# A change to a kernel

A Trainium2 kernel in raw Bass. Each change is traced through the code before it is run; then its result is given, and at the end why.

## The inputs

From the reference program:

~~~python
D_MODEL = 1024
BATCH = 1
SEQ = 128
DEPTH = 2
DEC_BATCH = 1
DEC_SEQ = 512
PAST_LEN = 128
GRID_W = 64
GLA_HEADS = 4
GLA_DK = 128
GLA_DV = 256
GLA_LOWRANK = 16
GLA_TAU = 16.0
GLA_CHUNK = 64
FNET_GROUPS = 4
FNET_DG = 128
PEER_HEADS = 8
PEER_NKEYS = 128
PEER_DQ = 256
PEER_TOPK = 16
PEER_EXPERTS = PEER_NKEYS * PEER_NKEYS
PEER_BLOCK = 128
ROPE_THETA = 10000.0
EPS = 1e-6
QK_W = GLA_HEADS * GLA_DK
V_W = GLA_HEADS * GLA_DV
F_W = FNET_GROUPS * FNET_DG
IN_W = 2 * QK_W + 2 * V_W + 2 * GLA_LOWRANK + F_W + 2 * D_MODEL
kernel_name = "hybrid_gla_fnet_peer_diffusion_step"
_drawn_inputs = setup_inputs
def setup_inputs(seed: int = 0) -> dict:
    key = jax.random.key(seed)
    ks = jax.random.split(key, 24)
    f32 = jnp.float32
    nrm = lambda k, shape, s: jax.random.normal(k, shape, f32) * s
    D = D_MODEL
    return {
        "x_prompt": nrm(ks[0], (BATCH, SEQ, D), 1.0),
        "x_sample": nrm(ks[1], (DEC_BATCH, DEC_SEQ, D), 1.0),
        "state_gla": nrm(ks[2], (DEC_BATCH, DEPTH, 2, GLA_HEADS, GLA_DK, GLA_DV), 2.0),
        "c": nrm(ks[3], (DEC_BATCH, D), 1.0),
        "c_ctx": nrm(ks[4], (D,), 1.0),
        "w_mod": nrm(ks[5], (DEPTH, D, 6 * D), 0.5 * D ** -0.5),
        "b_mod": nrm(ks[6], (DEPTH, 6 * D), 0.02),
        "norm1": 1.0 + nrm(ks[7], (DEPTH, D), 0.02),
        "w_in": nrm(ks[8], (DEPTH, D, IN_W), D ** -0.5),
        "w_af": nrm(ks[9], (DEPTH, GLA_LOWRANK, QK_W), GLA_LOWRANK ** -0.5),
        "b_af": nrm(ks[10], (DEPTH, QK_W), 0.1),
        "w_ab": nrm(ks[11], (DEPTH, GLA_LOWRANK, QK_W), GLA_LOWRANK ** -0.5),
        "b_ab": nrm(ks[12], (DEPTH, QK_W), 0.1),
        "gla_norm": 1.0 + nrm(ks[13], (DEPTH, V_W), 0.02),
        "w_gla_out": nrm(ks[14], (DEPTH, V_W, D), V_W ** -0.5),
        "w_four_out": nrm(ks[15], (DEPTH, F_W, D), F_W ** -0.5),
        "w_out": nrm(ks[16], (DEPTH, D, D), D ** -0.5),
        "norm2": 1.0 + nrm(ks[17], (DEPTH, D), 0.02),
        "w_query": nrm(ks[18], (DEPTH, D, PEER_HEADS * PEER_DQ), D ** -0.5),
        "sub_keys": nrm(ks[19], (DEPTH, PEER_HEADS, 2, PEER_NKEYS, PEER_DQ // 2), (PEER_DQ // 2) ** -0.5),
        "expert_u": nrm(ks[20], (DEPTH, PEER_EXPERTS, D), D ** -0.5),
        "expert_v": nrm(ks[21], (DEPTH, PEER_EXPERTS, D), 1.0),
        "final_norm": 1.0 + nrm(ks[22], (D,), 0.02),
    }
def setup_inputs(seed=0):
    import zlib
    import numpy as np
    out = dict(_drawn_inputs(seed))
    spreads = {}
    factors = {'state_gla': 2.973, 'gla_norm': 3.782, 'final_norm': 2.822}
    for name, (base, spread) in spreads.items():
        noise = np.random.default_rng([zlib.crc32(name.encode()), seed]).standard_normal(out[name].shape)
        drawn = base * np.exp(spread * noise) if base else spread * noise
        out[name] = __import__('jax').numpy.asarray(drawn.astype(out[name].dtype))
    for name, factor in factors.items():
        out[name] = (out[name] * factor).astype(out[name].dtype)
    return out
~~~

## The kernel

This version passes the check below. Parts that the changes do not touch are left out, as marked.

~~~python
from contextlib import ExitStack
import concourse.bass as bass
import numpy as np
from concourse import mybir
F32 = mybir.dt.float32
U32 = mybir.dt.uint32
ALU = mybir.AluOpType
ACT = mybir.ActivationFunctionType
AX_X = mybir.AxisListType.X
P = 128
D = 1024
KC = D // P
DEPTH = 2
TP, TS = 128, 512
T = TP + TS
CTX, LAT = 0, 1
N = (TP, TS)
NT = (TP // P, TS // P)
COLS = (slice(0, TP), slice(TP, T))
GRID_W = 64
# ... lines 21 to 28 left out
PH = 8
HH = PH // 2
NKEYS = 128
TOPK = 16
# ... lines 33 to 36 left out
PICKS = PH * TOPK
# ... lines 38 to 42 left out
GS = 4
U_RING, V_RING = (4, 6), (4, 4)
LAG = 2 * GS
# ... lines 46 to 57 left out
SLOTS = 4
WCOLS = 256
SLOT = KC * WCOLS * 4
MODS = 6 * D // WCOLS
MOD_FIRST = 4
MOD_RING = 3
def fill_order():
    order = []
    for l in range(DEPTH):
        for s in (CTX, LAT):
# ... lines 68 to 75 left out
            order += [("z", l, s, z, i) for z in range(KC) for i in range(4)]
            order += [("out", l, s, c) for c in range(KC)]
            order += [("query", l, s, h) for h in range(PH)]
# ... lines 79 to 85 stand in the diff
    for n, what in enumerate(FILLS):
        loads[n % SLOTS] += 1
        values.append(16 * loads[n % SLOTS])
    return values
FILL_VALUE = fill_values()
def constants():
# ... lines 92 to 102 left out
    row, col = tok // GRID_W, tok % GRID_W
# ... lines 104 to 118 left out
    lat = np.stack([np.cos(a5), -np.sin(a5)], 1) / np.sqrt(TS)
    lat = lat.reshape(4, P, 2, TS).transpose(1, 0, 2, 3).reshape(P, -1)
    ctx = np.stack([np.cos(a), -np.sin(a)], 1).reshape(P, -1) / np.sqrt(TP)
# ... lines 122 to 124 left out
def weave(*programs):
    waiting = []
    for n, program in enumerate(programs):
        at = next(program, None)
        if at is not None:
            waiting.append((at, n, program))
    while waiting:
        first = min(waiting, key=lambda w: w[:2])
        waiting.remove(first)
        at = next(first[2], None)
        if at is not None:
            waiting.append((max(at, first[0]), first[1], first[2]))
def clock(start, pace):
    return lambda x: start + pace * x
HEAD_US = 92.0
# ... lines 140 to 146 stand in the diff
    return LAT_AT + LAT_PLACE * p
def query_us(h, j):
    return 17.0 * h if h < LATE_HEADS else LATE_US + LATE_PACE * (2 * (h - LATE_HEADS) + j)
# ... lines 150 to 157 left out
def exp_group(u):
    first, pace = unit_piece(u)
    return -int(-(first + pace * PIECES[UNITS[LAT][u][2]][1] - 6.0) // GS) + 1
# ... lines 161 to 168 stand in the diff
def laid_out(inputs):
    f = {name: np.asarray(a) for name, a in inputs.items()}
    def chunks(w, width):
        l, rows, columns = w.shape
# ... lines 173 to 199 left out
def build(nc, x_prompt, x_sample, vectors, w_mod_first, w_mod_turned, cond_rows, w_qk, w_v, w_r, w_lr, w_u, w_zg, w_zf, w_gla_out, w_four_out, w_out,
# ... lines 201 to 204 left out
    def place(name, shape, dt=F32, at=None):
        n = int(np.prod(shape[1:])) * 4
        off = cursor[0] if at is None else at[0]
        t = nc.alloc_sbuf_tensor_at(name, shape, dt, offset=off)
        nxt = (off + n + 31) & ~31
        if at is None:
            cursor[0] = nxt
        else:
            at[0] = nxt
        return t
    cst = place("cst", [P, C_W])
    xT = place("xT", [P, KC, T])
    hT = place("hT", [P, KC, T])
# ... lines 218 to 229 left out
    wts_ctx = place("wts_ctx", [P, NT[CTX], PICKS])
    idx_ctx = place("idx_ctx", [P, NT[CTX], PICKS], U32)
    slots_at = cursor[0]
    zone = slots_at + SLOTS * SLOT
    end = nc.sbuf_usable_end
    slot, raw8, raw4 = [], [], []
    for i in range(SLOTS):
        at = slots_at + i * SLOT
# ... lines 238 to 240 left out
    def mix_area(s):
# ... lines 242 to 271 left out
        a.table = place(f"table_{tag}", [P, TABLE_W[s]], at=[zone + 48 * n])
        a.mT = place(f"mT_{tag}", [P, KC, n], at=[zone + 16 * n])
        a.end = zone + area_end
        return a
# ... lines 276 to 282 stand in the diff
        a.top = place(f"top_{tag}", [P, HH, 2, TOPK], at=at)
        a.ti = place(f"ti_{tag}", [P, HH, 2, TOPK], U32, at=at)
        a.tif = place(f"tif_{tag}", [P, 2, HH, TOPK], at=at)
        a.cand = place(f"cand_{tag}", [P, HH, NCAND], at=at)
        a.best = place(f"best_{tag}", [P, HH, TOPK], at=at)
        a.sel = place(f"sel_{tag}", [P, HH, TOPK], U32, at=at)
        a.parts_int = place(f"parts_int_{tag}", [P, 4, HH, TOPK], U32, at=at)
        a.parts = place(f"parts_{tag}", [P, 4, HH, TOPK], at=at)
        a.place_no = place(f"place_no_{tag}", [P, HH, TOPK], at=at)
        a.step = place(f"step_{tag}", [P, 2, HH, TOPK], at=at)
        a.rank_ab = place(f"rank_ab_{tag}", [P, 2, HH, TOPK], at=at)
        a.keyf = place(f"keyf_{tag}", [P, 2, HH, TOPK], at=at)
        a.bsum = place(f"bsum_{tag}", [P, HH], at=at)
        q = at if queries_at is None else queries_at
        a.qry = [place(f"qry{i}_{tag}", [P, 2, N[s]], at=q) for i in range(2)]
        a.skT = [place(f"skT{i}_{tag}", [P, 2, P], at=q) for i in range(2)]
        return a
    e = [area[LAT].end]
    choosing = [e[0]]
    peer = [peer_area(CTX, choosing, None)]
    peer[CTX].u = [place(f"ubuf{i}_ctx", [P, D], at=e) for i in range(U_RING[CTX])]
    peer[CTX].v = [place(f"vbuf{i}_ctx", [P, D], at=e) for i in range(V_RING[CTX])]
    acc = place("acc", [P, D], at=e)
    assert e[0] <= end, (e[0], end)
    m_at = [zone + 69632]
    crow = place("crow", [P, 2, D], at=m_at)
    modw = [place("modw0", [P, 2, D], at=m_at)]
    assert m_at[0] == area[LAT].end
    m_at = [choosing[0]]
    products = place("products", [P, D], at=m_at)
    modw.append(place("modw1", [P, 2, D], at=m_at))
# ... lines 314 to 320 stand in the diff
    assert q[0] <= area[CTX].end
    out_nat = [place(f"out_nat{t}", [P, D], at=[area[CTX].end + t * PH * 2 * P * 4]) for t in range(NT[LAT])]
    peer[LAT].wts = place("wts_lat", [P, NT[LAT], PICKS], at=e)
    peer[LAT].idx = place("idx_lat", [P, NT[LAT], PICKS], U32, at=e)
    xnat0 = place("xnat0", [P, KC, P], at=e)
    peer[LAT].u = [place(f"ubuf{i}_lat", [P, D], at=e) for i in range(U_RING[LAT])]
# ... lines 327 to 332 stand in the diff
    cos, sin = cst[:, C_COS:C_COS + TS], cst[:, C_SIN:C_SIN + TS]
    mask = [cst[:, C_MF:C_MF + 128].bitcast(U32), cst[:, C_MB:C_MB + 128].bitcast(U32)]
    reset = cst[:, C_RESET:C_RESET + TS]
    cdsd = cst[:, C_CDSD:C_CDSD + 256]
    with ExitStack() as ctx:
        pair = [ctx.enter_context(nc.psum_tensor(f"pair{i}", [P, D], F32)) for i in range(4)]
        ps = [pair[i // 2][:, (i % 2) * 512:(i % 2 + 1) * 512] for i in range(8)]
# ... lines 340 to 355 left out
        def sem(name):
            return ctx.enter_context(nc.semaphore(name))
# ... lines 358 to 360 left out
        s_skey = [sem(f"subkeys{i}_loaded") for i in range(2)]
        s_gu = [[sem(f"u_rows{i}_of{s}_gathered") for i in range(U_RING[s])] for s in range(2)]
        s_gv = [[sem(f"v_rows{i}_of{s}_gathered") for i in range(V_RING[s])] for s in range(2)]
        s_new, s_y = sem("new_state_stored"), sem("y_stored")
        s_set = sem("constants_set")
# ... lines 366 to 371 stand in the diff
        s_rs = [sem(f"rstd_of{s}") for s in range(2)]
        s_h = [sem(f"h_ready_of{s}") for s in range(2)]
# ... lines 374 to 386 left out
        s_x1 = [sem(f"x_mixed_of{s}") for s in range(2)]
        s_qm, s_qc, s_sm, s_sc = sem("query_mm"), sem("query_copied"), sem("score_mm"), sem("scores_copied")
        s_d, s_e, s_idx = sem("best_minus_max"), sem("best_exp"), sem("experts_chosen")
        s_xn, s_xnc = sem("x_natural"), sem("x_natural_copied")
        s_dot, s_gel, s_coef, s_diag = sem("dots_done"), sem("gelu_done"), sem("coef_ready"), sem("diagonals_ready")
        s_pv = [sem("ctx_v_rows_added"), sem("lat_v_rows_added")]
        s_on2 = sem("expert_out_copied")
        s_ot = [sem(f"expert_out_turned_of{s}") for s in range(2)]
        s_xu = [sem(f"tile_updated_of{s}") for s in range(2)]
# ... lines 396 to 398 left out
        def hold(eng, semaphore, value):
            if value > 0:
                eng.wait_ge(semaphore, value)
                eng.sem_inc(s_passed, 1)
        def need(eng, semaphore, value):
            if value > 0:
                eng.wait_ge(semaphore, value)
# ... lines 406 to 426 left out
        def tile_no(l, s, t):
            return l * NT[s] + t
# ... lines 429 to 450 left out
        def _(sp):
# ... lines 452 to 454 left out
            for f, what in enumerate(FILLS):
# ... lines 456 to 467 left out
                if kind == "qk":
# ... lines 469 to 472 left out
                    if h == 0:
                        sp.dma_start(area[s].wlr[:, :, :], w_lr[l, 0]).then_inc(s_wlr, 16)
# ... lines 475 to 486 left out
                elif kind == "z":
# ... lines 488 to 490 left out
                    if z == 0 and i == 3:
# ... lines 492 to 494 left out
                        sp.dma_start(area[s].table[:, :], fourier[:, TABLE_AT[s]:TABLE_AT[s] + TABLE_W[s]]).then_inc(s_table, 16)
# ... lines 496 to 500 left out
            sp.dma_start(y_prompt, hT[:, :, COLS[CTX]]).then_inc(s_y, 16)
            for k in range(0, KC, 2):
                hold(sp, s_h[LAT], 2 * DEPTH * KC + k + 2)
                sp.dma_start(y_sample[:, k:k + 2, :], hT[:, k:k + 2, COLS[LAT]]).then_inc(s_y, 16)
            hold(sp, s_y, 16 * (1 + KC // 2))
# ... lines 506 to 520 stand in the diff
                for p in range(p_end + lag):
                    if p < p_end:
# ... lines 523 to 528 stand in the diff
                            hold(pool, s_dot, place_of(l, s) + p - ring_u + 1)
                        pool.indirect_dma_start(peer[s].u[n % ring_u][:, :], None, u_rows, bass.IndirectOffsetOnAxis(
                            ap=index[:, p // PICKS, p % PICKS:p % PICKS + 1], axis=0)).then_inc(s_gu[s][n % ring_u], 16)
                    p -= lag
                    if p >= 0:
                        n = ring_no(l, s, p)
                        if p >= ring_v:
                            hold(pool, s_pv[s], n - ring_v + 1)
                        pool.indirect_dma_start(peer[s].v[n % ring_v][:, :], None, v_rows, bass.IndirectOffsetOnAxis(
# ... lines 538 to 548 stand in the diff
        def _(pe):
            def mm(out, lhsT, rhs, first, last):
                return pe.matmul(out, lhsT, rhs, start=first, stop=last)
# ... lines 552 to 562 left out
            def modulation(j):
                if j > 0:
                    turn_row(j - 1)
                pe.wait_ge(*loaded(("mod", j)))
                w = slot[slot_of(("mod", j))]
                for k in range(KC):
                    last = mm(ps[1][0:2, 0:WCOLS], scond[:, k, :], w[:, k, :], k == 0, k == KC - 1)
                last.then_inc(s_mod, 1)
            def mix(l, s, at):
                n, nt, b, a, i0 = N[s], NT[s], bank[s], area[s], 2 * l + s
                hs = [hT[:, k, COLS[s]] for k in range(KC)]
                half = lambda ap, j: ap[:, j * n:(j + 1) * n]
                yield at(-35.0)
                if s == CTX and l > 0:
                    pe.wait_ge(s_xnc, l * (NT[0] + NT[1]))
                need(pe, s_x1[1 - s], (l + s) * KC)
                if s == CTX and l > 0:
                    pe.wait_ge(s_sc, 2 * (2 * l) * PH)
# ... lines 581 to 730 left out
                for chunk in range(KC):
                    yield at(OUT_US + OUT_C_US * chunk)
                    pe.wait_ge(*loaded(("out", l, s, chunk)))
                    if chunk >= nb:
                        pe.wait_ge(s_x1[s], l * KC + chunk - nb + 1)
# ... lines 736 to 744 left out
                pe.wait_ge(s_x1[s], l * KC + KC)
# ... lines 746 to 748 left out
            def keys_loaded(l, s, h):
                pe.wait_ge(s_skey[h % 2], 16 * ((2 * l + s) * (PH // 2) + h // 2 + 1))
            def turn_x(l, s, t, dst):
                at = COLS[s].start + t * P
                for k in range(KC):
                    last = pe.transpose(dst[:, k * P:(k + 1) * P], hT[:, k, at:at + P], ident)
                last.then_inc(s_xn, 1)
            def turn_out(l, s, t, half, source):
                for k in range(4 * half, 4 * half + 4):
# ... lines 758 to 773 stand in the diff
                        need(pe, s_xu[LAT], 2 * tile_no(l, LAT, 0))
                    pe.wait_ge(*loaded(("query", l, s, h)))
                    w = slot[slot_of(("query", l, s, h))]
                    for j in range(2):
# ... lines 778 to 797 stand in the diff
                s, p1, n0 = LAT, peer[LAT], (2 * l + LAT) * PH
                def scores(h):
                    pe.wait_ge(s_qc, 2 * (n0 + h + 1))
# ... lines 801 to 808 left out
                def natural(t):
                    turn_x(l, s, t, pair[3 if t % 2 == 0 else 0])
                x0 = l * (NT[0] + NT[1]) + NT[0]
                for h in range(PH):
                    for j in range(2):
                        yield query_us(h, j)
                        if h == 0 and j == 0:
                            pe.wait_ge(s_x1[LAT], (l + 1) * KC)
# ... lines 817 to 819 left out
                        if h >= 1:
                            pe.wait_ge(s_qc, 2 * (n0 + h - 1) + j + 1)
                        else:
                            pe.wait_ge(s_xu[CTX], 2 * (l + 1))
# ... lines 824 to 843 left out
            def latent_sums(l):
                s, p1 = LAT, peer[LAT]
                groups = NT[s] * PICKS // GS
                per_tile = PICKS // GS
                for n in range(groups):
                    yield lat_added(n)
                    t = n // per_tile
                    if n == 0:
                        pe.wait_ge(s_x1[LAT], (l + 1) * KC)
                    if n % per_tile == 0 and t >= 1:
                        pe.wait_ge(s_on2, tile_no(l, s, t))
                    pe.wait_ge(s_diag, l * groups + n + 1)
                    for j in range(GS):
# ... lines 857 to 862 left out
                        last.then_inc(s_pv[s], 1)
                    if n % per_tile in (0, 4) and t >= 1:
                        half = n % per_tile // 4
                        if half:
                            pe.wait_ge(s_xu[s], 2 * tile_no(l, s, t - 1) + 1)
# ... lines 868 to 870 left out
                for half in range(2):
                    yield lat_added(groups) + 4.0 * half
                    t = NT[s] - 1
                    pe.wait_ge(s_on2, tile_no(l, s, t) + 1)
                    pe.wait_ge(s_xu[s], 2 * tile_no(l, s, t) + half)
                    turn_out(l, s, t, half, out_nat[t])
            def last_norm(s, at):
                yield at(0.0)
                pe.wait_ge(s_xnc, DEPTH * (NT[0] + NT[1]))
# ... lines 880 to 882 left out
            pe.wait_ge(s_cond, 1)
            for j in range(MOD_FIRST):
# ... lines 885 to 893 stand in the diff
        def _(act):
            def af(out, in_, fn, **kw):
                return nc.scalar.activation(out, in_, fn, **kw)
            def squares(s, chunk_ready, after_chunk=None):
                for k in range(KC):
                    if chunk_ready is not None:
                        need(act, s_x1[s] if chunk_ready[0] == 1 else s_x2[s], chunk_ready[1] + k + 1)
                    af(hT[:, k, COLS[s]], xT[:, k, COLS[s]], ACT.Square).then_inc(s_sq[s], 1)
                    if after_chunk is not None:
                        after_chunk(k)
            def rstd(s, norm_no, source):
# ... lines 905 to 908 left out
                af(rs[:, :], rs[:, :], ACT.Exp, scale=-0.5).then_inc(s_rs[s], 1)
            def mix(l, s, at):
# ... lines 911 to 928 left out
                af(a.lrT[:, :], b.lr, ACT.Copy).then_inc(s_lrT, 1)
                def copy_query(it):
                    act.wait_ge(s_qk, it + 1)
                    af(a.qk[:, 0, :], b.A[:, 0:n], ACT.Copy, scale=float(P) ** -0.5).then_inc(s_q, 1)
# ... lines 933 to 995 left out
                for i in range(2 * nt):
                    act.wait_ge(s_f1, f0 + i + 1)
                    af(a.ab[:, i // 2, 2 * (i % 2):2 * (i % 2) + 2, :, :], b.all[i % nb], ACT.Copy).then_inc(s_f1c, 1)
# ... lines 999 to 1019 left out
                for k in range(KC):
                    yield at(OUT_US + OUT_C_US * k + 6.5)
                    act.wait_ge(s_x1[s], l * KC + k + 1)
                    af(hT[:, k, COLS[s]], xT[:, k, COLS[s]], ACT.Square).then_inc(s_sq[s], 1)
                yield at(NORM2_US + 7.0)
                rstd(s, 2 * l + 1, b.ss)
            def natural(l, s, t, source, dst):
                act.wait_ge(s_xn, l * (NT[0] + NT[1]) + s * NT[0] + t + 1)
                af(dst, source[:, :].rearrange("p (k n) -> p k n", k=KC), ACT.Copy).then_inc(s_xnc, 1)
            def in_place(s, t):
                at = COLS[s].start + t * P
                return hT[:, :, at:at + P]
# ... lines 1032 to 1063 stand in the diff
                def score_copies(h):
                    for q in range(2):
                        act.wait_ge(s_sm, 2 * (n0 + h) + q + 1)
                        af(p1.sc[:, 2 * q:2 * q + 2, h, :, :], ps[4 + q][:, :].rearrange("p (t j n) -> p t j n", t=2, j=2), ACT.Copy).then_inc(s_sc, 1)
                for h in range(PH):
                    for j in range(2):
                        yield 17.0 * h + 7.0 + 7.0 * j if h < LATE_HEADS else query_us(h, j) + 7.5
                        if j == 0:
                            need(act, s_sm, 2 * (n0 + h - 1) if h >= 2 else 0)
                        act.wait_ge(s_qm, 2 * (n0 + h) + j + 1)
                        af(p1.qry[h % 2][:, j, :], ps[j][:, :], ACT.Copy).then_inc(s_qc, 1)
                    if 1 <= h < LATE_HEADS:
                        yield score_us(h - 1) + 2.0
                        score_copies(h - 1)
                    if h == PART:
                        yield natural_us(0) + 2.5
                        natural(l, s, 0, pair[3], xnat0[:, :, :])
                    if h == LATE_HEADS - 1:
                        yield LAT_CHOOSE + LAT_CHOOSE_PACE * (PIECES[PART][1] + 1)
                        exps(l, s, 0)
                    if h >= LATE_HEADS - 1:
                        yield score_us(h) + 2.0
                        score_copies(h)
                for t in range(1, NT[s]):
                    yield natural_us(t) + 2.0
                    natural(l, s, t, pair[3 if t % 2 == 0 else 0], in_place(s, t))
            def latent_sums(l):
                s = LAT
                groups, per_tile = NT[s] * PICKS // GS, PICKS // GS
                for n in range(groups):
                    t = n // per_tile
                    yield lat_place(GS * n + GS) + 0.3
                    gelu(l, s, n)
                    yield lat_place(GS * n + 6) + 0.2
                    act.wait_ge(s_coef, l * groups + n + 1)
                    if n >= 2:
                        act.wait_ge(s_pv[s], l * NT[s] * PICKS + (n - 1) * GS)
                    for j in range(GS):
                        last = af(diag[n % 2][:, j, :], ident, ACT.Copy, scale=coef[n % 3][:, j:j + 1])
                    last.then_inc(s_diag, 1)
                    if n in EXP_AFTER:
                        exps(l, s, EXP_AFTER[n])
                    if n % per_tile == per_tile - 1:
# ... lines 1107 to 1112 stand in the diff
                yield at(10.0)
                rstd(s, 2 * DEPTH, ps[4][:, 0:N[s]])
            act.wait_ge(s_set, 1)
            act.wait_ge(s_cols, 16)
            af(scond[:, :, 0], cols0[:, 8:16], ACT.Exp, scale=-1.0)
            af(scond[:, :, 1], cols0[:, 0:8], ACT.Exp, scale=-1.0).then_inc(s_econd, 1)
            act.wait_ge(s_crow, 16)
            af(csig[:, :, :], crow[:, :, :], ACT.Exp, scale=-1.0).then_inc(s_csig, 1)
            for j in range(MOD_FIRST):
                act.wait_ge(s_mod, j + 1)
# ... lines 1123 to 1131 stand in the diff
        @block.vector
        def _(dve):
            v = nc.vector
            tt, ts, stt = v.tensor_tensor, v.tensor_scalar, v.scalar_tensor_tensor
# ... lines 1136 to 1150 left out
            def norm_scale(l, a):
                dve.drain()
                stt(nscale[l][:, a, :, :], modT[l][:, 8 + 24 * a:16 + 24 * a, :], 1.0,
                    cols[l][:, 48 + 8 * a:56 + 8 * a].unsqueeze(2).to_broadcast([P, KC, 2]), ALU.add, ALU.mult)
# ... lines 1155 to 1166 stand in the diff
                    if j % 8 == 7:
                        first = 0 if (l, j) != (0, 7) else 2 * MOD_FIRST
                        chunks = slice(2 * j - 14 + first, 2 * j + 2)
                        dve.drain()
                        tt(modT[l][:, chunks, :], modT[l][:, chunks, :],
# ... lines 1172 to 1177 stand in the diff
                        yield at(2.0 * n + i)
                        mod_rows(m, i)
            def mix(l, s, at):
# ... lines 1181 to 1276 left out
                for z in range(KC):
# ... lines 1278 to 1284 left out
                    tt(a.mT[:, z, :], a.sg[0][:, :], a.sg[1][:, :], ALU.add).then_inc(s_mg, 1)
                for chunk in range(KC):
                    yield at(OUT_US + OUT_C_US * chunk + 6.0)
                    dve.wait_ge(s_out, z_no(l, s, chunk) + 1)
                    stt(xT[:, chunk, c], b.all[(4 * KC + chunk) % nb][:, 0:n], modT[l][:, 16 + chunk, s:s + 1], xT[:, chunk, c],
                        ALU.mult, ALU.add).then_inc(s_x1[s], 1)
# ... lines 1291 to 1297 stand in the diff
                sc = a.sc[:, t, h0:h0 + nh, :, :]
                count = iter(range(100))
# ... lines 1300 to 1373 left out
                dve.wait_ge(s_e, unit_no(l, s) + u + 1)
# ... lines 1375 to 1378 left out
                tt(a.wts[:, t, own].rearrange("p (h k) -> p h k", k=TOPK), a.best[:, hs, :],
                   a.bsum[:, hs].unsqueeze(2).to_broadcast([P, nh, TOPK]), ALU.mult).then_inc(s_idx, 1)
                dve.drain()
            def dot(l, s, p, x):
# ... lines 1383 to 1386 left out
                v.tensor_tensor_reduce(rows_of, x, rows_of, 1.0, 0.0, ALU.mult, ALU.add,
                                       araw[n % 3][:, p % GS:p % GS + 1]).then_inc(s_dot, 1)
            def coefficients(l, s, n):
                t, g = n // (PICKS // GS), n % (PICKS // GS)
                dve.wait_ge(s_gel, place_of(l, s) // GS + n + 1)
                return tt(coef[n % 3][:, :], gel[n % 3][:, :], peer[s].wts[:, t, g * GS:(g + 1) * GS], ALU.mult)
            def natural(s, t):
                at = COLS[s].start + t * P
                return hT[:, :, at:at + P]
            def update(l, s, t, half):
                dve.wait_ge(s_ot[s], 2 * tile_no(l, s, t) + half + 1)
                at = slice(COLS[s].start + t * P, COLS[s].start + (t + 1) * P)
                for k in range(4 * half, 4 * half + 4):
                    last = stt(xT[:, k, at], ps[0][:, (k % 4) * P:(k % 4 + 1) * P], modT[l][:, 40 + k, s:s + 1], xT[:, k, at],
                               ALU.mult, ALU.add)
                    if t == NT[s] - 1 and k < 4 * half + 3:
                        last.then_inc(s_x2[s], 1)
                last.then_inc(s_xu[s], 1)
# ... lines 1405 to 1416 stand in the diff
                        dot(l, s, p, natural(s, 0))
                    q = p - LAG
                    if q >= 0:
                        n, j, r = q // GS, q % GS, ring_no(l, s, q)
                        if j == 0:
                            coefficients(l, s, n)
                        dve.drain()
                        dve.wait_ge(s_gv[s][r % V_RING[s]], gathered(V_RING[s], r))
                        row = peer[s].v[r % V_RING[s]][:, :]
                        if q == 0:
                            last = ts(acc[:, :], row, coef[n % 3][:, j:j + 1], None, ALU.mult)
                        else:
# ... lines 1429 to 1435 stand in the diff
                yield from choose(l, s, 0, clock(LAT_CHOOSE, LAT_CHOOSE_PACE))
                picking, due = iter(()), None
                for p in range(NT[s] * PICKS):
                    t = p // PICKS
                    if p in UNIT_AT[s]:
                        picking, u = iter(()), UNIT_AT[s][p] + 1
                        if u < len(UNITS[s]):
                            first, pace = unit_piece(u)
# ... lines 1444 to 1446 left out
                    if p % PICKS == 0:
                        dve.wait_ge(s_xnc, l * (NT[0] + NT[1]) + NT[0] + t + 1)
# ... lines 1449 to 1458 left out
                coefficients(l, s, groups - 1).then_inc(s_coef, 1)
# ... lines 1460 to 1471 left out
            ts(scond[:, :, :], scond[:, :, :], 1.0, None, ALU.add)
            dve.drain()
            v.reciprocal(scond[:, :, :], scond[:, :, :])
# ... lines 1475 to 1487 stand in the diff
                        dve.wait_ge(s_mt, MOD_FIRST)
                        n = 4 * MOD_FIRST
# ... lines 1490 to 1500 stand in the diff
def kernel(**inputs):
    import concourse.bacc as _bacc
    from concourse.bass_utils import run_bass_kernel_spmd as _run
# ... lines 1504 to 1514 left out
~~~

## The check

Each version is built for the chip and then run in the instruction-level simulator with its race detector on. The run must end, and the outputs must be finite and agree with the reference within bounds. A version can fail by a data race, a semaphore race, a deadlock, NaN or inf, wrong values, a read of memory that it has not written, or a refusal by the build. The simulator fills memory that was never written with NaN and refuses most reads of bytes that still belong to an earlier tile. The race detector takes semaphore waits and drains, with what follows from them, as order. Queue order serves between TensorE's matmuls and transposes, except in the row-tile case below; on another engine it does not order a compute instruction's write after an earlier compute instruction's read, whatever the distance. It also counts as data races, when nothing orders them, two engines on one PSUM bank and 32-partition quadrant, reads included; two matmuls from different row tiles of one tiling mode into one bank and quadrant; and two Pool instructions in which different Q7 cores both read or both write the same 16 partitions, the cores being counted from each operand's start partition. A wait on an engine's compute instruction covers its earlier compute instructions. Most reads of SBUF or PSUM bytes last written under another tensor's name are refused, padding included.

## Change 1, to the kernel above

~~~diff
--- before.py
+++ after.py
@@ -79,7 +79,7 @@
     return order
 FILLS = fill_order()
 MOD_ROWS = [(l, j) for l in range(DEPTH) for j in range(MODS) if l > 0 or j >= MOD_FIRST]
-MOD_EARLY, MOD_UNDER_CTX = MODS // 3 - MOD_FIRST, 36
+MOD_EARLY, MOD_UNDER_CTX, MOD_BEFORE_QUERIES = MODS // 3 - MOD_FIRST, 28, 36
 FILL = {what: n for n, what in enumerate(FILLS)}
 def fill_values():
     loads, values = SLOTS * [0], []
@@ -140,7 +140,8 @@
 FOURIER_US, MERGE_US, MERGE_Z_US, OUT_US, OUT_C_US, NORM2_US = 384.0, 412.0, 20.0, 574.0, 6.0, 624.0
 def head_us(h):
     return 16.0 + HEAD_US * h
-CTX_PLACE, CTX_AT, CTX_CHOOSE = 3.4, 195.0, 60.0
+CTX_AT, CTX_BEND, CTX_PLACE, CTX_PLACE_LATE, CTX_CHOOSE, CTX_CHOOSE_PACE = (195.0, 30.0), 480.0, (4.4, 6.0), (2.3, 2.3), 60.0, 3.0
+CTX_HEAD = 8.0
 LAT_PLACE, LAT_AT, LAT_CHOOSE, LAT_CHOOSE_PACE = 2.6, 80.0, 52.0, 1.2
 LATE_HEADS, LATE_US, LATE_PACE = 4, 84.0, 18.0
 def lat_place(p):
@@ -161,8 +162,13 @@
 EXP_AFTER = {exp_group(u): u for u in range(1, len(UNITS[LAT]))}
 def lat_added(n):
     return lat_place(GS * n + GS) + 8.0
-def ctx_place(p):
-    return CTX_AT + CTX_PLACE * p
+def ctx_place(l, p):
+    before_bend = int((CTX_BEND - CTX_AT[l]) / CTX_PLACE[l])
+    return CTX_AT[l] + CTX_PLACE[l] * min(p, before_bend) + CTX_PLACE_LATE[l] * max(p - before_bend, 0)
+LATE_CTX_US = 1195.0
+LATE_KEYS_AT = {int((LATE_CTX_US + 26.0 + CTX_HEAD * (h - 1) - LAT_AT) / LAT_PLACE) + 8 if h else
+                int((LATE_CTX_US - 10.0 - LAT_AT) / LAT_PLACE): h for h in range(PH) if h != 1}
+MOD_LATE_US = ctx_place(0, PICKS + LAG) + 14.0
 class Area:
     pass
 VECTORS = (("b_mod", 48), ("norm1", 8), ("norm2", 8), ("gla_norm", 8), ("b_af", 4), ("b_ab", 4))
@@ -276,7 +282,7 @@
     area = [mix_area(CTX), mix_area(LAT)]
     mrow = place("mrow", [2, WCOLS], at=[area[CTX].end - 1024])
     def peer_area(s, at, queries_at):
-        tag = ("ctx", "lat")[s]
+        tag = ("ctx", "lat")[s] if at[0] != zone else "late_ctx"
         a = Area()
         a.sc = place(f"sc_{tag}", [P, NT[s], PH, 2, P], at=at)
         a.hot = place(f"hot_{tag}", [P, HH, TOPK, TOPK], at=at)
@@ -314,7 +320,16 @@
     assert m_at[0] <= e[0]
     modw.append(place("modw2", [P, 2, D], at=[zone + 57344]))
     csig = place("csig", [P, 2, D], at=[zone + 32768])
-    peer[CTX].wts, peer[CTX].idx = wts_ctx, idx_ctx
+    m_at = [area[LAT].end]
+    crow_late = place("crow_late", [P, 2, D], at=m_at)
+    modw_late = [place(f"modw_late{i}", [P, 2, D], at=m_at) for i in range(MOD_RING)]
+    products_late = place("products_late", [P, D], at=m_at)
+    assert m_at[0] == e[0]
+    late_at = [zone]
+    late_context = peer_area(CTX, late_at, None)
+    assert late_at[0] <= area[CTX].end
+    for a in (peer[CTX], late_context):
+        a.wts, a.idx = wts_ctx, idx_ctx
     e = [area[CTX].end]
     q = [zone]
     peer.append(peer_area(LAT, e, q))
@@ -327,6 +342,9 @@
     peer[LAT].v = [place(f"vbuf{i}_lat", [P, D], at=e) for i in range(V_RING[LAT])]
     diag = [place(f"diag{i}", [P, GS, P], at=e) for i in range(2)]
     assert e[0] <= end, (e[0], end)
+    CONTEXT_BANK, CONTEXT_TURN = (0, 4), (0, 3)
+    def context_area(l):
+        return peer[CTX] if l == 0 else late_context
     ident = cst[:, C_ID:C_ID + 128]
     rotT = cst[:, C_ROT:C_ROT + 128]
     iota = cst[:, C_IOTA:C_IOTA + 128]
@@ -366,6 +384,7 @@
         s_econd, s_cond = sem("cond_exp"), sem("cond_ready")
         s_mod, s_mr, s_mt = sem("mod_mm"), sem("mod_row_copied"), sem("mod_turned")
         s_crow, s_csig, s_mdot = sem("cond_rows_loaded"), sem("cond_rows_exp"), sem("mod_rows_dotted")
+        s_csil = sem("cond_rows_ready")
         s_modw = [sem(f"mod_rows{i}_loaded") for i in range(MOD_RING)]
         s_sq = [sem(f"squares_of{s}") for s in range(2)]
         s_ss = [sem(f"square_sums_of{s}") for s in range(2)]
@@ -506,15 +525,18 @@
         @block.gpsimd
         def _(pool):
             pool.dma_start(crow[:, :, :], cond_rows).then_inc(s_crow, 16)
-            for m, (l, j) in enumerate(MOD_ROWS):
-                if m >= MOD_RING:
-                    hold(pool, s_mdot, m - MOD_RING + 1)
-                pool.dma_start(modw[m % MOD_RING][:, :, :], w_mod_turned[l, j]).then_inc(s_modw[m % MOD_RING], 16)
+            def load_mods(these, buffers):
+                for m in these:
+                    l, j = MOD_ROWS[m]
+                    if m >= MOD_RING and not MOD_UNDER_CTX <= m < MOD_UNDER_CTX + MOD_RING:
+                        hold(pool, s_mdot, m - MOD_RING + 1)
+                    pool.dma_start(buffers[m % MOD_RING][:, :, :], w_mod_turned[l, j]).then_inc(s_modw[m % MOD_RING], 16)
+            load_mods(range(MOD_UNDER_CTX), modw)
             def load_keys(l, s, heads):
                 for h in heads:
                     n = (2 * l + s) * PH + h
                     hold(pool, s_sm, 2 * (n - 1))
-                    pool.dma_start(peer[s].skT[h % 2][:, :, :], sub_keys[l, h]).then_inc(s_skey[h % 2], 16)
+                    pool.dma_start((context_area(l) if s == CTX else peer[s]).skT[h % 2][:, :, :], sub_keys[l, h]).then_inc(s_skey[h % 2], 16)
             def gather(l, s):
                 p_end, lag = NT[s] * PICKS, LAG
                 ring_u, ring_v, index = U_RING[s], V_RING[s], peer[s].idx
@@ -523,6 +545,10 @@
                         n = ring_no(l, s, p)
                         if s == LAT and p in UNIT_AT[s]:
                             hold(pool, s_idx, unit_no(l, s) + UNIT_AT[s][p] + 1)
+                        if (l, s) == (0, LAT) and p in LATE_KEYS_AT:
+                            if LATE_KEYS_AT[p] == 0:
+                                hold(pool, s_x1[CTX], 2 * KC)
+                            load_keys(1, CTX, [LATE_KEYS_AT[p]] if LATE_KEYS_AT[p] else [0, 1])
                         if s == LAT and p in (24, 36):
                             load_keys(l, s, [PH - 2 + (p - 24) // 12])
                         if p >= ring_u:
@@ -538,11 +564,21 @@
                             ap=index[:, p // PICKS, p % PICKS:p % PICKS + 1], axis=0)).then_inc(s_gv[s][n % ring_v], 16)
             for l in range(DEPTH):
                 hold(pool, s_x2[LAT], l * KC)
-                load_keys(l, CTX, range(PH))
+                if l == 0:
+                    load_keys(l, CTX, range(PH))
                 hold(pool, s_idx, unit_no(l, CTX) + 2)
                 gather(l, CTX)
+                if l == 0:
+                    hold(pool, s_xu[CTX], 2)
+                    pool.dma_start(crow_late[:, :, :], cond_rows).then_inc(s_crow, 16)
+                    load_mods(range(MOD_UNDER_CTX, MOD_UNDER_CTX + 2), modw_late)
+                    hold(pool, s_csil, 2)
+                    load_mods(range(MOD_UNDER_CTX + 2, MOD_BEFORE_QUERIES + 1), modw_late)
                 hold(pool, s_x1[LAT], (l + 1) * KC)
-                load_keys(l, LAT, range(PH - 2))
+                load_keys(l, LAT, range(2))
+                if l == 0:
+                    load_mods(range(MOD_BEFORE_QUERIES + 1, len(MOD_ROWS)), modw_late)
+                load_keys(l, LAT, range(2, PH - 2))
                 hold(pool, s_x2[CTX], (l + 1) * KC)
                 gather(l, LAT)
         @block.tensor
@@ -758,16 +794,17 @@
                     at = (k - 4 * half) * P
                     last = pe.transpose(ps[0][:, at:at + P], source[:, k * P:(k + 1) * P], ident)
                 last.then_inc(s_ot[s], 1)
-            def context_peer(l):
-                s, p0, n0 = CTX, peer[CTX], (2 * l + CTX) * PH
+            def context_queries(l, at):
+                s, p0, n0 = CTX, context_area(l), (2 * l + CTX) * PH
+                bank0 = CONTEXT_BANK[l]
                 def scores(h):
                     pe.wait_ge(s_qc, 2 * (n0 + h + 1))
                     keys_loaded(l, s, h)
                     for j in range(2):
-                        last = mm(ps[h % 2][:, j * P:(j + 1) * P], p0.qry[h % 2][:, j, :], p0.skT[h % 2][:, j, :], True, True)
+                        last = mm(ps[bank0 + h % 2][:, j * P:(j + 1) * P], p0.qry[h % 2][:, j, :], p0.skT[h % 2][:, j, :], True, True)
                     last.then_inc(s_sm, 2)
                 for h in range(PH):
-                    yield 20.0 + 7.0 * h
+                    yield at(20.0 + CTX_HEAD * h)
                     if h >= 2:
                         pe.wait_ge(s_sc, 2 * (n0 + h - 1))
                     elif h == 0:
@@ -778,20 +815,22 @@
                         for k in range(KC):
                             if h == 0 and j == 0:
                                 pe.wait_ge(s_h[s], (2 * l + 1) * KC + k + 1)
-                            last = mm(ps[h % 2][:, j * P:(j + 1) * P], w[:, k, j * P:(j + 1) * P], hT[:, k, COLS[s]], k == 0, k == KC - 1)
+                            last = mm(ps[bank0 + h % 2][:, j * P:(j + 1) * P], w[:, k, j * P:(j + 1) * P], hT[:, k, COLS[s]], k == 0, k == KC - 1)
                     last.then_inc(s_qm, 2)
                     if h >= 1:
-                        yield 20.0 + 7.0 * h + 6.0
+                        yield at(20.0 + CTX_HEAD * h + 6.0)
                         scores(h - 1)
-                yield 83.0
+                yield at(27.0 + CTX_HEAD * PH)
                 scores(PH - 1)
-                yield 86.0
+                yield at(30.0 + CTX_HEAD * PH)
                 pe.wait_ge(s_sc, 2 * (n0 + PH))
-                turn_x(l, s, 0, pair[0])
-                yield ctx_place(PICKS + LAG) + 3.0
+                turn_x(l, s, 0, pair[CONTEXT_TURN[l]])
+            def context_sums(l):
+                s = CTX
+                yield ctx_place(l, PICKS + LAG) + 3.0
                 pe.wait_ge(s_pv[s], (l + 1) * PICKS)
                 for half in range(2):
-                    yield ctx_place(PICKS + LAG) + 3.0 + 4.0 * half
+                    yield ctx_place(l, PICKS + LAG) + 3.0 + 4.0 * half
                     need(pe, s_xu[s], 2 * l + half if half else 0)
                     turn_out(l, s, 0, half, acc)
             def latent_queries(l):
@@ -885,9 +924,9 @@
                 modulation(j)
             turn_row(MOD_FIRST - 1)
             weave(mix(0, CTX, clock(0.0, 0.38)))
-            weave(mix(0, LAT, clock(85.0, 1.0)), context_peer(0))
-            weave(latent_queries(0), latent_sums(0), mix(1, CTX, clock(310.0, 1.6)))
-            weave(mix(1, LAT, clock(85.0, 1.0)), context_peer(1))
+            weave(mix(0, LAT, clock(85.0, 1.0)), context_queries(0, clock(0.0, 1.0)), context_sums(0))
+            weave(latent_queries(0), latent_sums(0), mix(1, CTX, clock(310.0, 1.32)), context_queries(1, clock(LATE_CTX_US, 1.0)))
+            weave(mix(1, LAT, clock(85.0, 1.0)), context_sums(1))
             weave(latent_queries(1), latent_sums(1), last_norm(CTX, clock(330.0, 1.5)))
             weave(last_norm(LAT, clock(0.0, 1.0)))
         @block.scalar
@@ -1032,32 +1071,36 @@
             def exps(l, s, u):
                 act.wait_ge(s_d, unit_no(l, s) + u + 1)
                 own = slice(0, UNITS[s][u][2])
-                af(peer[s].best[:, own, :], peer[s].best[:, own, :], ACT.Exp).then_inc(s_e, 1)
+                best = (context_area(l) if s == CTX else peer[s]).best
+                af(best[:, own, :], best[:, own, :], ACT.Exp).then_inc(s_e, 1)
             def gelu(l, s, n):
                 act.wait_ge(s_dot, place_of(l, s) + (n + 1) * GS)
                 af(gel[n % 3][:, :], araw[n % 3][:, :], ACT.Gelu_apprx_tanh).then_inc(s_gel, 1)
-            def context_peer(l):
-                s, p0, n0 = CTX, peer[CTX], (2 * l + CTX) * PH
+            def context_queries(l, at):
+                s, p0, n0 = CTX, context_area(l), (2 * l + CTX) * PH
+                bank0 = CONTEXT_BANK[l]
                 def score_copy(h):
                     act.wait_ge(s_sm, 2 * (n0 + h + 1))
-                    af(p0.sc[:, 0, h, :, :], ps[h % 2][:, 0:2 * P].rearrange("p (j n) -> p j n", j=2), ACT.Copy).then_inc(s_sc, 2)
+                    af(p0.sc[:, 0, h, :, :], ps[bank0 + h % 2][:, 0:2 * P].rearrange("p (j n) -> p j n", j=2), ACT.Copy).then_inc(s_sc, 2)
                 for h in range(PH):
-                    yield 20.0 + 7.0 * h + 5.0
+                    yield at(20.0 + CTX_HEAD * h + 5.0)
                     act.wait_ge(s_qm, 2 * (n0 + h + 1))
                     need(act, s_sm, 2 * (n0 + h - 1) if h >= 2 else 0)
-                    af(p0.qry[h % 2][:, :, :], ps[h % 2][:, 0:2 * P].rearrange("p (j n) -> p j n", j=2), ACT.Copy).then_inc(s_qc, 2)
+                    af(p0.qry[h % 2][:, :, :], ps[bank0 + h % 2][:, 0:2 * P].rearrange("p (j n) -> p j n", j=2), ACT.Copy).then_inc(s_qc, 2)
                     if h >= 1:
-                        yield 20.0 + 7.0 * h + 7.5
+                        yield at(20.0 + CTX_HEAD * h + 7.5)
                         score_copy(h - 1)
-                yield 84.5
+                yield at(28.5 + CTX_HEAD * PH)
                 score_copy(PH - 1)
-                yield 88.0
-                natural(l, s, 0, pair[0], in_place(s, 0))
+                yield at(32.0 + CTX_HEAD * PH)
+                natural(l, s, 0, pair[CONTEXT_TURN[l]], in_place(s, 0))
                 for u in range(2):
-                    yield CTX_CHOOSE + 63.0 * u + 3.0 * 15 + 2.0
+                    yield at(CTX_CHOOSE + CTX_CHOOSE_PACE * (21 * u + 15) + 2.0)
                     exps(l, s, u)
+            def context_sums(l):
+                s = CTX
                 for n in range(PICKS // GS):
-                    yield ctx_place(GS * n + GS) + 0.5
+                    yield ctx_place(l, GS * n + GS) + 0.5
                     gelu(l, s, n)
             def latent_queries(l):
                 s, p1, n0 = LAT, peer[LAT], (2 * l + LAT) * PH
@@ -1107,6 +1150,10 @@
                         yield lat_added(n) + 7.5
                         act.wait_ge(s_pv[s], (tile_no(l, s, t) + 1) * PICKS)
                         af(out_nat[t][:, :], pair[1][:, :], ACT.Copy).then_inc(s_on2, 1)
+            def late_conditions(at):
+                yield at(0.0)
+                act.wait_ge(s_crow, 32)
+                af(modw_late[0][:, :, :], crow_late[:, :, :], ACT.Exp, scale=-1.0).then_inc(s_csig, 1)
             def last_norm(s, at):
                 yield at(-5.0)
                 squares(s, (2, (DEPTH - 1) * KC))
@@ -1123,9 +1170,10 @@
                 need(act, s_mt, j)
                 af(mrow[:, :], ps[1][0:2, 0:WCOLS], ACT.Copy).then_inc(s_mr, 1)
             weave(mix(0, CTX, clock(0.0, 0.38)))
-            weave(mix(0, LAT, clock(85.0, 1.0)), context_peer(0))
-            weave(latent_queries(0), latent_sums(0), mix(1, CTX, clock(310.0, 1.6)))
-            weave(mix(1, LAT, clock(85.0, 1.0)), context_peer(1))
+            weave(mix(0, LAT, clock(85.0, 1.0)), context_queries(0, clock(0.0, 1.0)), context_sums(0),
+                  late_conditions(clock(MOD_LATE_US, 1.0)))
+            weave(latent_queries(0), latent_sums(0), mix(1, CTX, clock(310.0, 1.32)), context_queries(1, clock(LATE_CTX_US, 1.0)))
+            weave(mix(1, LAT, clock(85.0, 1.0)), context_sums(1))
             weave(latent_queries(1), latent_sums(1), last_norm(CTX, clock(330.0, 1.5)))
             weave(last_norm(LAT, clock(0.0, 1.0)))
             act.wait_ge(s_new, DEPTH * HEADS * 2 * 16)
@@ -1155,12 +1203,13 @@
                 dve.drain()
             def mod_rows(m, i):
                 l, j = MOD_ROWS[m]
+                buffers, rows, unused = (modw, crow, products) if m < MOD_UNDER_CTX else (modw_late, crow_late, products_late)
                 if i == 0:
                     dve.wait_ge(s_modw[m % MOD_RING], 16 * (m // MOD_RING + 1))
                 dve.drain()
-                row = modw[m % MOD_RING][:, i, :]
-                for q, result in ((0, products[:, :]), (1, row)):
-                    last = v.tensor_tensor_reduce(result, row, crow[:, q, :], 1.0, 0.0, ALU.mult, ALU.add,
+                row = buffers[m % MOD_RING][:, i, :]
+                for q, result in ((0, unused[:, :]), (1, row)):
+                    last = v.tensor_tensor_reduce(result, row, rows[:, q, :], 1.0, 0.0, ALU.mult, ALU.add,
                                                   modT[l][:, 2 * j + i, q:q + 1])
                 if i == 1:
                     last.then_inc(s_mdot, 1)
@@ -1172,6 +1221,17 @@
                            cols[l][:, chunks].unsqueeze(2).to_broadcast([P, 16 - first, 2]), ALU.add)
                         if j != 15:
                             norm_scale(l, j // 16)
+            def conditions(n, rows, exps):
+                dve.wait_ge(s_csig, n)
+                ts(exps[:, :, :], exps[:, :, :], 1.0, None, ALU.add)
+                dve.drain()
+                v.reciprocal(exps[:, :, :], exps[:, :, :])
+                dve.drain()
+                tt(rows[:, :, :], rows[:, :, :], exps[:, :, :], ALU.mult).then_inc(s_csil, 1)
+                dve.drain()
+            def late_conditions(at):
+                yield at(2.0)
+                conditions(2, crow_late, modw_late[0])
             def modulation(these, at):
                 for n, m in enumerate(these):
                     for i in range(2):
@@ -1291,7 +1351,7 @@
                 yield at(NORM2_US + 9.0)
                 norm(s, 2 * l + 1, lambda k: nscale[l][:, 1, k, s:s + 1], lambda k: modT[l][:, 24 + k, s:s + 1])
             def choose(l, s, u, at):
-                a = peer[s]
+                a = context_area(l) if s == CTX else peer[s]
                 t, h0, nh = UNITS[s][u]
                 hs = slice(0, nh)
                 own = slice(h0 * TOPK, (h0 + nh) * TOPK)
@@ -1405,12 +1465,14 @@
                 if t == NT[s] - 1:
                     dve.drain()
                     dve.sem_inc(s_x2[s], 1)
-            def context_peer(l):
+            def context_choices(l, at):
+                for u in range(2):
+                    first = CTX_CHOOSE + 21 * u * CTX_CHOOSE_PACE
+                    yield from choose(l, CTX, u, lambda x, first=first: at(first + CTX_CHOOSE_PACE * x))
+            def context_sums(l):
                 s = CTX
-                for u in range(2):
-                    yield from choose(l, s, u, clock(CTX_CHOOSE + 63.0 * u, 3.0))
                 for p in range(PICKS + LAG):
-                    yield ctx_place(p)
+                    yield ctx_place(l, p)
                     if p == 0:
                         dve.wait_ge(s_xnc, l * (NT[0] + NT[1]) + 1)
                     if p < PICKS:
@@ -1429,7 +1491,7 @@
                             last = stt(acc[:, :], row, coef[n % 3][:, j:j + 1], acc[:, :], ALU.mult, ALU.add)
                         last.then_inc(s_pv[s], 1)
                 for half in range(2):
-                    yield ctx_place(PICKS + LAG) + 6.0 + 4.0 * half
+                    yield ctx_place(l, PICKS + LAG) + 6.0 + 4.0 * half
                     update(l, s, 0, half)
             def latent_sums(l):
                 s, groups, per_tile = LAT, NT[LAT] * PICKS // GS, PICKS // GS
@@ -1475,13 +1537,7 @@
             dve.drain()
             tt(scond[:, :, 0], scond[:, :, 0], cols0[:, 8:16], ALU.mult)
             tt(scond[:, :, 1], scond[:, :, 1], cols0[:, 0:8], ALU.mult).then_inc(s_cond, 1)
-            dve.wait_ge(s_csig, 1)
-            ts(csig[:, :, :], csig[:, :, :], 1.0, None, ALU.add)
-            dve.drain()
-            v.reciprocal(csig[:, :, :], csig[:, :, :])
-            dve.drain()
-            tt(crow[:, :, :], crow[:, :, :], csig[:, :, :], ALU.mult)
-            dve.drain()
+            conditions(1, crow, csig)
             for m in range(MOD_EARLY):
                 for i in range(2):
                     if (m, i) == (MOD_EARLY - 1, 1):
@@ -1490,11 +1546,13 @@
                         tt(modT[0][:, 0:n // 2, :], ps[1][:, WCOLS:WCOLS + n].rearrange("p (n q) -> p n q", q=2),
                            cols[0][:, 0:n // 2].unsqueeze(2).to_broadcast([P, n // 2, 2]), ALU.add)
                     mod_rows(m, i)
-            weave(mix(0, CTX, clock(0.0, 0.38)), modulation(range(MOD_EARLY, MOD_UNDER_CTX), clock(-5.0, 2.9)))
-            weave(mix(0, LAT, clock(85.0, 1.0)), context_peer(0),
-                  modulation(range(MOD_UNDER_CTX, len(MOD_ROWS)), clock(12.0, 2.75)))
-            weave(latent_sums(0), mix(1, CTX, clock(310.0, 1.6)))
-            weave(mix(1, LAT, clock(85.0, 1.0)), context_peer(1))
+            weave(mix(0, CTX, clock(0.0, 0.38)), modulation(range(MOD_EARLY, MOD_UNDER_CTX), clock(-5.0, 3.6)))
+            weave(mix(0, LAT, clock(85.0, 1.0)), context_choices(0, clock(0.0, 1.0)), context_sums(0),
+                  late_conditions(clock(MOD_LATE_US, 1.0)),
+                  modulation(range(MOD_UNDER_CTX, MOD_BEFORE_QUERIES), clock(MOD_LATE_US + 6.0, 2.7)))
+            weave(latent_sums(0), modulation(range(MOD_BEFORE_QUERIES, len(MOD_ROWS)), clock(0.0, 2.7)),
+                  mix(1, CTX, clock(310.0, 1.32)), context_choices(1, clock(LATE_CTX_US, 1.0)))
+            weave(mix(1, LAT, clock(85.0, 1.0)), context_sums(1))
             weave(latent_sums(1), last_norm(CTX, clock(330.0, 1.5)))
             weave(last_norm(LAT, clock(0.0, 1.0)))
 _OUTS = [(P, KC, TP), (P, KC, TS), (1, DEPTH, 2, HEADS, P, DV)]
~~~

### Trace

**1. Hunks in order.**
- Constants: `MOD_UNDER_CTX` 36→28, `MOD_BEFORE_QUERIES` 36, new clocks, `LATE_KEYS_AT`, `MOD_LATE_US`.
- Memory: `crow_late`, `modw_late0..2`, `products_late` over the context rings; a second context area `late_ctx` at `zone`.
- PSUM: layer 1 context queries move to `ps[4]`/`ps[5]`, their transpose to `pair[3]`.
- New semaphore `s_csil`; `s_crow` and `s_csig` get a second use.
- Pool: `load_mods` split in four; layer 1 context keys are loaded inside `gather(0, LAT)`.
- PE, ACT, DVE: `context_peer` split into queries/choices and sums. For layer 1 the first part runs beside `latent_sums(0)`.

**2. Space of the late modulation buffers.** The old rings start at `area[LAT].end`: 4 u + 4 v + `acc` = 9 × 4096 = 36864 bytes. The new set is 8192 + 3 × 8192 + 4096 = 36864. `assert m_at[0] == e[0]` holds.

**3. Space of `late_ctx`.** Its parts are sc 8192, hot 4096, top/ti/tif 1536, best and sel 512, parts_int and parts 2048, place_no 256, step/rank_ab/keyf 1536, bsum 32, qry and skT 4096. That is 22304 plus `cand`. The size of `area[CTX]` and `NCAND` are left out, so `assert late_at[0] <= area[CTX].end` cannot be summed. The tag test `at[0] != zone` names only this area `late_ctx`, so no name is doubled.

**4. Modulation counts.** `MOD_ROWS` has 20 + 24 = 44 entries. m = 28, 29, 30 go to slots 1, 2, 0 of `modw_late` without the `s_mdot` hold. Slot 1 has then had loads 1, 4, …, 28, ten of them; the wait is 16·(28//3+1) = 160. Could the load of m = 28 meet an unfinished wait for m = 25? Pool first holds `s_xu[CTX]` at 2, and DVE increments that after the weave containing m = 25. For m = 30, slot 0 also holds the exponentials, and `hold(pool, s_csil, 2)` sits before it. m = 31 holds `s_mdot` at 29. The last load, 43, holds 41. Counts agree.

**5. Old readers of those bytes.** `crow_late` lies on u rows 0 and 1, `products_late` on `acc`. PE reads `acc` in `turn_out`; DVE waits `s_ot` before `update`, then increments `s_xu`. Context dots and sums are earlier on DVE. Pool's load is ordered by the hold. DVE's writes come later: `MOD_LATE_US` is `ctx_place(0, 136) + 14` ≈ 656, the last update at +10.

**6. The second condition pass.** Pool raises `s_crow` to 32, ACT waits 32 and writes `modw_late[0]`, DVE waits `s_csig` 2, drains between its steps, and increments `s_csil` to 2. The first wait on `s_crow` at 16 is passed long before the second increment. All of `crow_late` is loaded before it is read.

**7. Readiness of modT.** Layer 0 rows end at m = 19, clock 3.6·31 − 5 ≈ 107; mix(0, CTX) needs the gate at 0.38·574 ≈ 218. Layer 1 rows end at about 41 in the third weave; mix(1, CTX) begins near 264.

**8. Modulation rows 36–43 beside the latent phase.** Can latent writes land on `modw_late`? The u gathers hold `s_idx`, which DVE raises in `choose`, at 52 or later and so behind the modulation (≤ 41). ACT's `sc_lat` and `xnat0` writes have no such order. The crow assertions put `area[LAT].end` at zone + 86016; `xnat0` ends at `area[CTX].end` + 50976 + cand. These overlap only if the context area and `cand` together exceed roughly 34 KiB. That size is left out, though the whole latent list must still fit under `end`.

**9. Key places.** h = 0 gives int(1105/2.6) = 425; h = 2..7 give 449, 453, 456, 459, 462, 465. All are distinct and below 512. `s_skey` counts are 16·(8 + h//2 + 1), in order n = 16, 17, ….

**10. Deadlock at p = 425.** Pool holds `s_x1[CTX]` at 16. DVE emits the last of these at 310 + 1.32·622 ≈ 1131, place 404. Pool has issued u rows through 424 and v rows through 416, so neither PE nor DVE needs a later gather first. No cycle.

**11. Deadlock at the middle key, h = 4, p = 456.** Hold is `s_sm` ≥ 38, head 18, whose PE place is 1195 + 50 = 1245. Groups before it satisfy 4n + 4 ≤ 445; v rows through 447 are issued. PE then needs key 4 at 1261. Passing p = 456 takes dot 451 (DVE 1250) and `s_pv` for row 448, so ≥ 445, group 111 at about 1253. Key 7 at 465 needs dot 459 (about 1271) and group 113 (about 1274), before scores at 1286. No wait closes a loop.

**12. Unit counters.** Context choices of layer 1 start at 1255. The last latent unit must be chosen before its first place. If that is 448, the time is 1245, ahead of 1255; the unit table is left out. Both kinds are on DVE, so `s_d` and `s_idx` rise in emission order.

**13. PSUM.** Latent sums use `pair[1]` and `ps[0]`; late queries use 4, 5, then 6 and 7. The `s_sc` waits cover reuse of 4 and 5; mix(1, CTX) ends with `pe.wait_ge(s_x1[s], l * KC + KC)`, and the query waits `s_h`, later than ACT's rstd. Does mix(1, LAT) overwrite `pair[3]` while ACT reads it? The square sums need ACT's squares, queued after `natural`; a wait on those covers it. For `ps[0]` in `context_sums(1)`, `s_pv` ≥ 256 follows the latent updates on DVE.

**14. Late area against its neighbours.** ACT writes qry after `s_qm`, which follows `s_h`, so DVE and PE are done with mix(1, CTX). The skT DMA is ordered only by `s_x1[CTX]`; whether `rs` lies there is left out. SP's `wlr` for (1, LAT) may be issued during the late queries, with its hold left out. Had it held only `s_x1[CTX]`, it could race; a hold on `s_x2[LAT]` would cover the choices, which end near 1381 before the last update past 1411. `wts_ctx` and `idx_ctx` lie outside the zone, so mix(1, LAT) does not destroy them.

**15. Fill order.** query(1, CTX) still precedes the (1, LAT) fills, both in `FILLS` and on PE. For layer 0 the last query is at 76 and the first latent head at 101.

**16. Weighing.** No printed line yields a failure. The riskiest new accesses are the late keys and scores written in the zone; `hold(pool, s_x1[CTX], 2 * KC)` closes the printed part. What remains is unseen SP holds and area sizes. The forecast is that it will pass.

Verdict before the run: it passes the check (chance of passing: 71 in 100).

### Result

The version deadlocked.

~~~text
DeadlockException: Deadlock detected!
simulate(): machine quiescent with 14 timeline(s) still parked — deadlock:
  Core 0: DVE waits for ACT, ACT waits for DVE.
  Core 0: DVE is stuck at I-30267 (TensorTensor, kernel.py:1452): gelu_done (Sem208) is 128 and must be >= 129. ACT I-24263 (Activation, kernel.py:935) would add 1, but comes 2 instructions after I-24259, where ACT is stuck; 191 more instructions would add to it.
  Core 0: ACT is stuck at I-24259 (Activation, kernel.py:935): x_mixed_of0 (Sem196) is 10 and must be >= 11. DV
~~~

## Trying a fix

DVE waits in `coefficients` for `gelu_done` 129: after 32 context groups, latent group 96. ACT is in the `Square` of `mix(1, CTX)` for chunk 2, wanting `x_mixed_of0` 11; the message is cut after that. ACT yields that `Square` at 310 + 1.32·592.5 = 1092.1. `gelu(96)` asks for 1089.1, but tile 2's `out_nat` copy sits before it at `lat_added(95) + 7.5` = 1093.9, and `weave` never moves a program back. DVE adds chunk 2 at 1091.44, likely just after `coefficients(96)` at place 389, 1091.4. So each engine waits for the other's later instruction. The new clock 1.32 (was 1.6) moved the output chunks into this gap. The repair must keep each `gelu` at its own place; another clock would only move the collision.

~~~diff
--- before.py
+++ after.py
@@ -1134,8 +1134,14 @@
                 s = LAT
                 groups, per_tile = NT[s] * PICKS // GS, PICKS // GS
+                def copy_out(t):
+                    act.wait_ge(s_pv[s], (tile_no(l, s, t) + 1) * PICKS)
+                    af(out_nat[t][:, :], pair[1][:, :], ACT.Copy).then_inc(s_on2, 1)
                 for n in range(groups):
                     t = n // per_tile
                     yield lat_place(GS * n + GS) + 0.3
                     gelu(l, s, n)
+                    if n % per_tile == 0 and t >= 1:
+                        yield lat_added(n - 1) + 7.5
+                        copy_out(t - 1)
                     yield lat_place(GS * n + 6) + 0.2
                     act.wait_ge(s_coef, l * groups + n + 1)
@@ -1147,8 +1153,6 @@
                     if n in EXP_AFTER:
                         exps(l, s, EXP_AFTER[n])
-                    if n % per_tile == per_tile - 1:
-                        yield lat_added(n) + 7.5
-                        act.wait_ge(s_pv[s], (tile_no(l, s, t) + 1) * PICKS)
-                        af(out_nat[t][:, :], pair[1][:, :], ACT.Copy).then_inc(s_on2, 1)
+                yield lat_added(groups - 1) + 7.5
+                copy_out(NT[s] - 1)
             def late_conditions(at):
                 yield at(0.0)
~~~

`gelu(96)` is now emitted at 1089.1, before the `Square` at 1092.1, so DVE can pass `coefficients(96)` and add chunk 2. The copy keeps its place at 1093.9, before group 96's diagonals at 1094.2, which PE needs together with `s_on2`. There are still four copies a layer, so counts hold, and no space changes. The late keys, scores and choices have not run yet; a race or refusal in the zone, over left-out holds and sizes, is the main risk. Chance of passing: 66 in 100.

The patched version deadlocked.

~~~text
DeadlockException: Deadlock detected!
simulate(): machine quiescent with 11 timeline(s) still parked — deadlock:
  Core 0: PE waits for DVE, DVE waits for ACT, ACT waits for PE.
  Core 0: PE is stuck at I-18781 (EventSemaphore, just before kernel.py:587): tile_updated_of1 (Sem217) is 6 and must be >= 8. DVE I-30959 (TensorScalarPtr, kernel.py:1464) would add 1, but comes 398 instructions after I-30537, where DVE is stuck; 9 more instructions would add to it.
  Core 0: DVE is stuck at I-30537 (TensorTensor, kernel.py:1456): gelu_done (Sem208) is 141 and must be >= 142. ACT I-24385 (Activation, kernel.py:935) would add 1, but comes 2 instructions after I-24382, where ACT is stuck; 178 more instructions would add to it.
[cut]
~~~

### A second try, on top of the first

The first fault is gone: DVE passed 129, and a fault hidden behind it now shows. PE waits for `tile_updated_of1` 8. That is `need(pe, s_xu[LAT], 2 * tile_no(l, LAT, 0))` at head 0 of `context_queries(1)`, place 1215: all eight half-tile updates of latent layer 0, the last past 1411. DVE waits for `gelu_done` 142, that is 32 + 109 + 1, latent group 109; ACT emits that `gelu` at 1224.3. The ACT wait is cut, but likely it is the query copy at 1220, needing `s_qm` from PE. The change moved the queries beside `latent_sums(0)` and kept a wait made for `ps[0]`, though layer 1 uses `ps[4]` and `ps[5]`. The wait also kept `mix(1, LAT)` on PE behind those updates, so it belongs before that weave.

~~~diff
--- before.py
+++ after.py
@@ -808,6 +808,4 @@
                     if h >= 2:
                         pe.wait_ge(s_sc, 2 * (n0 + h - 1))
-                    elif h == 0:
-                        need(pe, s_xu[LAT], 2 * tile_no(l, LAT, 0))
                     pe.wait_ge(*loaded(("query", l, s, h)))
                     w = slot[slot_of(("query", l, s, h))]
@@ -927,4 +925,5 @@
             weave(mix(0, LAT, clock(85.0, 1.0)), context_queries(0, clock(0.0, 1.0)), context_sums(0))
             weave(latent_queries(0), latent_sums(0), mix(1, CTX, clock(310.0, 1.32)), context_queries(1, clock(LATE_CTX_US, 1.0)))
+            pe.wait_ge(s_xu[LAT], 2 * tile_no(1, LAT, 0))
             weave(mix(1, LAT, clock(85.0, 1.0)), context_sums(1))
             weave(latent_queries(1), latent_sums(1), last_norm(CTX, clock(330.0, 1.5)))
~~~

Head 0 now waits for its weights and `s_h[CTX]`, due near 1146, and `s_h` also orders banks 4 and 5 after `mix(1, CTX)`. In layer 0 the removed wait was for zero. The moved wait needs only DVE updates whose `turn_out` calls PE has already emitted. Risks remain: `choose` at 1255 may wait for more heads than its unit needs, and left-out SP holds may let a load for `mix(1, LAT)` meet the late area. A pass is somewhat likelier than not. Chance of passing: 62 in 100.

The patched version passed the check.

The run confirms that both cycles are gone in the simulator; no chip ran the patched version. The moved wait keeps an order that the kernel had before the change: there `context_peer(1)` came to it at 20, ahead of the first entry of `mix(1, LAT)` at 50. The banks of `mix(1, LAT)` are left out, so whether that program needs the wait is not shown. "another clock would only move the collision" is false of `clock(310.0, 1.6)`, with which the kernel before the change passed. The place of `coefficients(96)` and the stuck query copy were guesses at left-out or cut text.

## Why change 1 failed

Waits in fixed queues must not form a cycle, and the emission order that `weave` gives, with `max(at, first[0])`, decides whether they do. What protected the first place was `clock(310.0, 1.6)`: the square of chunk 2 came at 1258, far from a tile boundary.

The second rule: a wait must not need increments that depend on later instructions of the same engine. Before the change, `context_peer(1)` ran in the weave after `latent_sums(0)`, with all its `turn_out` calls already on PE's queue.

Both rules come from code and messages. The Trainium skill's hang guide lists unsatisfiable semaphore waits as a cause; a chip would hang too.

The trace in hindsight. The conclusion of step 10, "No cycle", is false: the gathers it looked at close none, but the increments that Pool waits for never all come. It placed DVE's chunks among the latent places but never merged ACT's two programs. The printed yields were enough to see gelu pushed past the square.

Step 11, "No wait closes a loop", let PE run to 1245 and 1261 without visiting its own entry at 1215. The printed `need` on `s_xu[LAT]` there, with the last latent `turn_out` calls later on PE, settled a deadlock. Step 13 treated the late query banks and passed over this wait as well. Step 16, "No printed line yields a failure", is therefore false. The patched version keeps the buffer sizes, key places and modulation counts of steps 2, 4 and 9, and passed with them.

To carry over. When a program is moved into another weave or its clock changes, merge the yields of every engine, carrying the `max` delay past each late yield, and compare opposing waits. Evaluate each moved wait at its new place and check that its increments do not depend on later instructions of the same engine.
